# A change to a kernel

A Trainium2 kernel in raw Bass. Each change is traced through the code before it is run; then its result is given, and at the end why.

## The inputs

From the reference program:

~~~python
D_MODEL = 1024
BATCH = 1
SEQ = 256
DEPTH = 1
SB_HEADS = 8
SB_HEAD_DIM = 64
SB_WIDTH = SB_HEADS * SB_HEAD_DIM
SB_BLOCK = 128
POOL_WINDOWS = (2, 4, 8, 16)
POOL_GROUPS = 4
POOL_GROUP_DIM = 64
POOL_WIDTH = POOL_GROUPS * POOL_GROUP_DIM
GM_GROUPS = 4
GM_GROUP_DIM = 64
GM_WIDTH = GM_GROUPS * GM_GROUP_DIM
GM_CHUNK = 128
N_BRANCH = 3
D_FF = 4 * D_MODEL
RMS_EPS = 1e-6
IN_SIZES = (SB_WIDTH, SB_WIDTH, SB_WIDTH, POOL_WIDTH, GM_WIDTH, GM_WIDTH, N_BRANCH * D_MODEL)
D_IN = sum(IN_SIZES)
IN_SPLITS = tuple(int(s) for s in np.cumsum(IN_SIZES)[:-1])
DEPTH_2 = 2
N_MIXERS = 2
N_CONV_LAYERS = (DEPTH_2 + 1) // 2
N_ATTN_LAYERS = DEPTH_2 // 2
N_HEADS = 16
HEAD_DIM = D_MODEL // N_HEADS
MOBA_BLOCK = 256
MOBA_TOP_K = 3
Q_CHUNK = 64
CONV_WIDTH = 31
D_FF_2 = 4 * D_MODEL
N_MOD = 6
EPS = 1e-6
_drawn_inputs = setup_inputs
def setup_inputs(seed=0):
    out = dict(first_inputs(seed))
    for name, value in second_inputs(seed + 1).items():
        if name != "x":
            out[name + "_2"] = value
    return out
def setup_inputs(seed=0):
    import zlib
    import numpy as np
    out = dict(_drawn_inputs(seed))
    spreads = {}
    factors = {'gm_gain': 4.664,
     'b_spatial': 3.01,
     'mix_norm_g_2': 3.805,
     'conv_b_in_2': 8.0,
     'conv_dw_b_2': 8.0,
     'conv_ln_g_2': 4.692,
     'conv_ln_b_2': 8.0,
     'conv_b_out_2': 8.0,
     'attn_q_norm_g_2': 8.0,
     'attn_k_norm_g_2': 8.0}
    for name, (base, spread) in spreads.items():
        noise = np.random.default_rng([zlib.crc32(name.encode()), seed]).standard_normal(out[name].shape)
        drawn = base * np.exp(spread * noise) if base else spread * noise
        out[name] = __import__('jax').numpy.asarray(drawn.astype(out[name].dtype))
    for name, factor in factors.items():
        out[name] = (out[name] * factor).astype(out[name].dtype)
    return out
~~~

## The kernel

This version passes the check below. Parts that the changes do not touch are left out, as marked.

~~~python
from contextlib import ExitStack
import numpy as np
import concourse.bass as bass
from concourse import mybir
ALU = mybir.AluOpType
ACT = mybir.ActivationFunctionType
AX = mybir.AxisListType
F32 = mybir.dt.float32
F32R = mybir.dt.float32r
I32 = mybir.dt.int32
P = 128
SEQ = 256
TT = SEQ // P
D = 1024
KT = D // P
UNIT = 2048
RING = 4
EPS = 1e-6
# ... lines 19 to 22 left out
SB_HEADS = 8
AT_HEADS = 16
TAPS = 31
PAD = TAPS - 1
# ... lines 27 to 32 left out
U_OUT = 25
U_MLP = (29, 73, 121)
# ... lines 35 to 41 stand in the diff
                  ("conv_dw_b", 8), ("conv_ln_g", 8), ("conv_ln_b", 8), ("pool_scale", 2), ("c", 8)):
    PARAMS[_name] = (_at, _n)
# ... lines 44 to 51 stand in the diff
    c[:, C_ID:C_ID + P] = np.eye(P)
    c[:, C_ONE:C_ONE + P] = 1.0
    c[:, C_TRI:C_TRI + P] = i[:, None] > i[None, :]
    c[:, C_M01:C_M01 + P] = i[:, None] < i[None, :]
    c[:, C_KEEP:C_KEEP + P] = i[:, None] <= i[None, :]
    c[:, C_NEG:C_NEG + P] = np.where(i[:, None] < i[None, :], 0.0, NEG)
# ... lines 58 to 64 stand in the diff
        inv[HD * (g % 2):HD * (g % 2) + HD, g // 2] = 1.0 / np.minimum(t, float(w))
    return c, inv.reshape(P, 2 * SEQ)
def build_kernel(nc, x, w_in, w_pool, pool_scale, gm_gain, w_spatial, b_spatial, w_br_sb, w_br_pool,
# ... lines 68 to 73 left out
    with ctx:
# ... lines 75 to 81 left out
        def area(name, n):
            start = size[0]
            size[0] += n
            def at(tile, offset, shape, dt=F32):
                assert offset + nbytes(shape) <= n, (name, tile)
                return nc.alloc_sbuf_tensor_at(tile, shape, dt, offset=start + offset)
            return at
# ... lines 89 to 91 left out
        X = place("X", [P, TT, D])
        hTh = place("hTh", [P, KT, SEQ], F32R)
        hTl = place("hTl", [P, KT, SEQ], F32R)
        hid_area = area("hid", 16384)
        cst = place("cst", [P, C_END])
        pcol = place("pcol", [P, N_PCOL])
        modT = place("modT", [P, 96])
        cond = place("cond", [P, 16])
        stat = place("stat", [P, 352])
        zero_r = place("zero_r", [P, P], F32R)
        qk_gain = place("qk_gain", [P, 2])
# ... lines 103 to 109 stand in the diff
        ada_raw = ada_area("ada_raw", 0, [P, 2, 4, 512])
        ada_acc = acc_area("ada_acc", 0, [P, 512])
# ... lines 112 to 115 left out
        diag_n = big("diag_n", 0, [P, TT, P])
        junk_act = big("junk_act", 1024, [P, TT, 2, 512])
        junk_dve = big("junk_dve", 9216, [P, 512])
        y_tmp = big("y_tmp", 12288, [P, D])
# ... lines 120 to 126 stand in the diff
        kT = big("kT", 28672, [P, 4, SEQ])
        gv_sq = big("gv_sq", 16384, [P, SEQ])
# ... lines 129 to 136 left out
        pa = row_area("pa", 4224, [P, 2, 16 + SEQ])
        pb = row_area("pb", 6400, [P, 2, 16 + SEQ])
# ... lines 139 to 150 stand in the diff
        aS = hid_area("aS", 0, [P, 4, 2, 384])
        aT = big("aT", 24576, [P, 2, 2, 384])
        qT2 = ada_area("qT2", 0, [P, KT, SEQ])
        kT2 = ada_area("kT2", 8192, [P, KT, SEQ])
        ps = ctx.enter_context(nc.psum_tensor("ps", [P, 8, 512], F32))
        ident = cst[:, C_ID:C_ID + P]
        ones = cst[:, C_ONE:C_ONE + P]
        tri = cst[:, C_TRI:C_TRI + P]
        m01 = cst[:, C_M01:C_M01 + P]
# ... lines 160 to 165 stand in the diff
        def sem(name):
            return ctx.enter_context(nc.semaphore(name))
# ... lines 168 to 170 left out
        used = sem("used")
        ada_landed = [sem(f"ada_landed{i}") for i in range(2)]
        ada_step = sem("ada_step")
# ... lines 174 to 177 left out
        par_in = [sem("par_in_first"), sem("par_in_rest")]
# ... lines 179 to 197 left out
        diag_ok = sem("diag_ok")
# ... lines 199 to 202 left out
        hT_lo = sem("hT_lo")
# ... lines 204 to 219 left out
        z_done = sem("z_done")
# ... lines 221 to 232 left out
        two_merged = sem("two_merged")
        merged = sem("merged")
# ... lines 235 to 246 stand in the diff
        cs_sig = sem("cs_sig")
        cs_y = sem("cs_y")
# ... lines 249 to 276 left out
        def pool_step(pool, u):
            n, slot = u + RING, u % RING
            pool.wait_ge(hi_made, n + 1)
            pool.wait_ge(lo_made, n)
            nc.gpsimd.tensor_tensor(lo[:, slot], raw[:, slot], hi[:, slot].bitcast(F32),
                                    ALU.subtract).then_inc(lo_made, 1)
        def act_step(act, u, j=None):
            act.wait_ge(used, u + 1)
            if not isinstance(u, int) or u + RING < N_UNITS:
                split_hi(act, u + RING, slot_of(u, j))
        def dve_step(dve, u, j=None, turn=False):
            if not isinstance(u, int) or u + RING < N_UNITS:
                split_lo(dve, u + RING, slot_of(u, j), turn)
        def slot_of(u, j):
            return (u if j is None else j) % RING
        def load(sp, n, src, j=None):
            slot = slot_of(n, j)
            if not isinstance(n, int) or n >= RING:
                sp.wait_ge(lo_made, n - (RING - 1))
            dst = raw[:, slot].rearrange("p (k n) -> p k n", k=src.shape[1])
            sp.dma_start(dst, src).then_inc(raw_landed[slot], 16)
        def rows3(w):
            return w.rearrange("(k p) n -> p k n", p=P)
        def unit_w(pe, u, j, act_h, act_l, k0, bank, first, nk=4, half=None):
# ... lines 301 to 304 left out
            for k4 in range(0, nk, 4):
                if k4 and half is not None:
                    pe.wait_ge(*half)
                for ct in range(UNIT // nk // P):
                    o = ps[:, bank + ct // 2, (ct % 2) * SEQ:(ct % 2 + 1) * SEQ]
                    c = slice(ct * P, (ct + 1) * P)
                    for k in range(k4, k4 + 4):
                        mm(pe, o, wh[:, k, c], act_h[:, k0 + k], first and k == 0 and ct % 2 == 0)
                        mm(pe, o, wh[:, k, c], act_l[:, k0 + k])
                        last = mm(pe, o, wl[:, k, c], act_h[:, k0 + k])
# ... lines 315 to 321 stand in the diff
            wl = lo[:, slot].rearrange("p (k n) -> p k n", k=nk)
            parts = UNIT // nk // cols
            for tt in range(TT):
                t = slice(tt * P, (tt + 1) * P)
                for c in range(parts):
# ... lines 327 to 332 stand in the diff
                if final and tt == 0:
                    last.then_inc(tile0_done, 1)
            last.then_inc(used, 1)
        def transposes(pe, src, ready, diag=None):
# ... lines 337 to 349 left out
        def hT_act(act, fill, b, scale, bias, mod=None):
            if mod is None:
                for k in range(KT):
                    act.wait_ge(tr_done, 4 * fill + k // 2 + 1)
                    nc.scalar.activation(hTh[:, k], tr_bank(k), ACT.Identity, bias=bias(k),
                                         scale=scale(k)).then_inc(hT_hi, 1)
                return
            for f in (0, 2):
                act.wait_ge(tr_done, 4 * fill + f + 1)
                for k in (2 * f, 2 * f + 1):
                    nc.scalar.activation(whole[:, k], tr_bank(k), ACT.Identity, bias=bias(k),
                                         scale=scale(k)).then_inc(whole_act, 1)
# ... lines 362 to 367 left out
        def hT_dve(dve, fill, b, scale, bias, mod=None):
# ... lines 369 to 392 left out
        def link(dve, ins):
            links["dve"] += 1
            ins.then_inc(dve_chain, 1)
            dve.wait_ge(dve_chain, links["dve"])
        def link_act(act, ins):
            links["act"] += 1
            ins.then_inc(act_chain, 1)
            act.wait_ge(act_chain, links["act"])
# ... lines 401 to 404 left out
        def rsqrt(dve, y, ss, v, a, n, ss2=None):
            if ss2 is None:
                link(dve, nc.vector.tensor_scalar(a, ss, 1.0 / n, EPS, ALU.mult, ALU.add))
            else:
                link(dve, nc.vector.scalar_tensor_tensor(out=a, in0=ss, scalar=EPS, in1=ss2, op0=ALU.add,
                                                         op1=ALU.add))
            nc.vector.tensor_scalar(y.bitcast(I32), a.bitcast(I32), 1, None,
                                    ALU.logical_shift_right).then_inc(dve_chain, 1)
            links["dve"] += 1
            link(dve, nc.vector.tensor_scalar(v, a, -0.5, None, ALU.mult))
            link(dve, nc.vector.tensor_scalar(y.bitcast(I32), y.bitcast(I32), -1.0, RSQRT_MAGIC,
                                              ALU.mult, ALU.add))
            for _ in range(3):
                link(dve, nc.vector.tensor_tensor(a, y, y, ALU.mult))
                link(dve, nc.vector.tensor_tensor(a, a, v, ALU.mult))
                link(dve, nc.vector.scalar_tensor_tensor(out=y, in0=a, scalar=1.5, in1=y, op0=ALU.add,
                                                         op1=ALU.mult))
        N_SS, N_Y, N_A, N_V = stat[:, 0:2], stat[:, 8:10], stat[:, 16:18], stat[:, 24:26]
        LN_EXP, SIGMOIDS = "natural_log_exp_and_others", "sigmoid_and_others"
        def halves(t, tt):
            return t[:, tt, 0:512], t[:, tt, 512:D]
        def ss_col(post, c, tt=0, n=1):
            at = 4 * post + 2 * c + tt
            return stat[:, at:at + n]
        def rstd_col(post, tt=0, n=1):
            at = 8 + 2 * post + tt
            return stat[:, at:at + n]
        def rstd(dve, post, tt=0, n=1):
# ... lines 433 to 457 left out
        def norm_act(act, norm, fill, b, free, scale, bias, mod=None, before=None):
# ... lines 459 to 485 left out
        def diagonals_dve(dve):
            i2, y2 = ident.unsqueeze(1).broadcast_to([P, TT, P]), rstd_col(0, 0, TT).unsqueeze(2)
            nc.vector.tensor_tensor(diag_n[:], i2, y2.broadcast_to([P, TT, P]), ALU.mult).then_inc(diag_ok, 1)
# ... lines 489 to 493 left out
        def norm_dve(dve, norm):
            if norm == 0:
                dve.wait_ge(x_in, 16)
            else:
                dve.wait_ge(x_ver, 2 * norm)
            square_last(dve)
            dve.wait_ge(ss_act, 3 * norm + 3)
            rstd_fast(dve, NORM_ROOT[norm], 0, 0, TT)
            diagonals_dve(dve)
        def dve_inc(s, n=1):
            nc.vector.sem_inc(s, n)
# ... lines 505 to 507 left out
        def norm_pe(pe, norm):
            if norm == 4:
                pe.wait_ge(row_kept, 2)
            stay_warm((16, 34, 36, 14, 14, 14)[norm])
            transposes(pe, lambda tt, k: X[:, tt, k * P:(k + 1) * P],
                       [(diag_ok, norm + 1 + (norm > 2))] * 2, diag_n)
        def y_bank(tt, c):
            return ps[:, 2 * tt + c]
        def y_half(tt, c):
            return halves((y_tmp, sqr)[tt][:].unsqueeze(1), 0)[c]
        def y_ready(eng, which, last, tt, c):
            if c == 0:
                eng.wait_ge(used, last)
            elif tt == 0:
                eng.wait_ge(tile0_done, which + 1)
            else:
                eng.wait_ge(used, last + 1)
        QUARTERS = ((0, 0), (1, 0), (0, 1), (1, 1))
        def post_act(act, which, last):
            nc.scalar.preload_act_table_set(LN_EXP)
            for tt, c in QUARTERS:
# ... lines 529 to 531 left out
                nc.scalar.activation(junk_act[:, tt, c], y_bank(tt, c), ACT.Square,
                                     scale=D ** -0.5, accum_out=ss_col(1, c, tt)).then_inc(ss_post, 1)
# ... lines 534 to 548 left out
        def gated_dve(dve, which, last, row, norm=True):
            for tt, c in QUARTERS:
# ... lines 551 to 553 left out
                ins = nc.vector.tensor_tensor(x, x, y, ALU.add)
# ... lines 555 to 561 left out
        def gate_row(pe, layer, i):
            pe.wait_ge(ada_kept, (10, 18, 18, 24)[2 * layer + i] + 1)
            for k in range(KT):
                m = layer * 48 + (2, 5)[i] * 8 + k
                last = nc.tensor.matmul(ps[:, 6 + k // 4, (k % 4) * P:(k % 4 + 1) * P],
                                        modT[:, m:m + 1].broadcast_to([P, P]), ident,
                                        start=True, stop=True)
            last.then_inc(row_bc, 1)
        def keep_row(act, layer, i):
            act.wait_ge(row_bc, 2 * layer + i + 1)
            nc.scalar.activation((row_a, row_b)[i][:], pair(6).rearrange("p b n -> p (b n)"),
                                 ACT.Copy).then_inc(row_kept, 1)
        def hid(t, c):
            return t[:, 4 * (c % 2):4 * (c % 2) + 4]
        def mlp_pe(pe, m):
            u0 = U_MLP[m]
            pe.wait_ge(hT_lo, 8 * (2, 5, 8)[m] + 4)
            unit_w(pe, u0, None, hTh, hTl, 0, 4, True)
            pe.wait_ge(hT_lo, 8 * (2, 5, 8)[m] + 8)
            unit_w(pe, u0 + 1, None, hTh, hTl, 4, 4, False)
# ... lines 582 to 587 stand in the diff
                unit_w(pe, u, j, hTh, hTl, 0, 4, True)
# ... lines 589 to 639 left out
            def square(chunk, free):
                pool.wait_ge(relu_done, chunk + 1)
                if free:
                    pool.wait_ge(hid_lo, chunk)
                nc.gpsimd.tensor_tensor(sqr[:], relu[:], relu[:], ALU.mult).then_inc(sq_done, 1)
# ... lines 645 to 650 left out
        ADA_TAIL = ((9, 0, 9), (17, 0, 11), (23, 1, 11))
# ... lines 652 to 718 left out
        def mlp_sp(sp, m, w1, w2, ada_free):
            u0 = U_MLP[m]
            v1, v2 = rows3(w1), rows3(w2)
            def first(n, j, c, h):
                load(sp, n, v1[:, 4 * h:4 * h + 4, bass.ds(c * 512, 512)], j)
            def second(n, j, c, h):
                load(sp, n, v2[:, bass.ds(c * 4, 4), h * 512:h * 512 + 512], j)
            for h in range(2):
                first(u0 + h, u0 + h, 0, h)
            for h in range(2):
                first(u0 + 2 + h, u0 + 2 + h, 1, h)
            sp.wait_ge(*ada_free)
            for h in range(2):
                ada_load(sp, ADA_HEAD[m], h)
            for h in range(2):
                second(u0 + 4 + h, u0 + 4 + h, 0, h)
            with nc.sync.Fori(0, 3, 1) as i:
                n, s = 8 * i + (u0 + 6), u0 + 6
                for j in range(8):
                    c = 2 * i + (2, 1, 3, 2)[j // 2]
                    (first, second)[j // 2 % 2](n + j, s + j, c, j % 2)
                    if m < 2 and j % 2 == 0:
                        ada_load(sp, ada_loop(m, i)[j // 4], j // 2 % 2)
            for h in range(2):
                second(u0 + 30 + h, u0 + 30 + h, 7, h)
                ada_load(sp, ADA_TAIL[m], h)
# ... lines 745 to 755 left out
            return mod_shift(layer, vec + 1, k)
# ... lines 757 to 769 stand in the diff
                                           in1=csg[:, k % 2, 0], op0=ALU.add, op1=ALU.mult).then_inc(cs_y, 1)
        def conv_lo(dve, k):
            dve.wait_ge(cs_y, k + 1)
            dve.wait_ge(hT_hi, 32 + k + 1)
            nc.vector.tensor_tensor(hTl[:, k], cxc[:, k], hTh[:, k].bitcast(F32),
                                    ALU.subtract).then_inc(hT_lo, 1)
        def chunk_bank(g):
            return 2 * (g % 2)
# ... lines 778 to 783 left out
        def _(sp):
            sp.dma_start(X[:], x.rearrange("a (t p) d -> p (a t) d", p=P)).then_inc(x_in, 16)
# ... lines 786 to 794 stand in the diff
                sp.dma_start(gm_row[:], row(gm_gain[0])).then_inc(misc_in, 16)
# ... lines 796 to 805 left out
            for c in range(4):
                for h in range(2):
                    load(sp, 2 * c + h, win[:, 4 * h:4 * h + 4, 512 * c:512 * c + 512])
                    if c == 0 and h == 0:
                        sp.wait_ge(par_in[0], 16 * N_PAR_DMAS[0])
# ... lines 811 to 826 left out
            def square(first, w):
                for c in range(2):
# ... lines 829 to 841 stand in the diff
                         rows3(attn_w_qkv_2[0])[:, 4 * h:4 * h + 4, 512 * c:512 * c + 512])
# ... lines 843 to 851 left out
        def _(pe):
            pe.wait_ge(par_in[0], 16 * N_PAR_DMAS[0])
            pe.wait_ge(cst_in, 16)
            nc.tensor.transpose(ps[:, 0, 0:N_MISC], prow[0:N_MISC, 0], ident[0:N_MISC, 0:N_MISC]).then_inc(
                par_tr, 1)
# ... lines 857 to 864 stand in the diff
            for c, bank in ((0, 0), (1, 2)):
                if c == 0:
                    pe.wait_ge(hT_lo, 4)
                unit_w(pe, 2 * c, None, hTh, hTl, 0, bank, True)
                if c == 0:
                    pe.wait_ge(hT_lo, 8)
# ... lines 871 to 881 left out
            unit_x(pe, U_GV, None, hTh, hTl, 0, lambda tt, c: ps[:, 2, tt * SEQ:(tt + 1) * SEQ],
                   True, nk=8, cols=SEQ)
# ... lines 884 to 950 left out
            pe.wait_ge(br_done, 2)
            unit_x(pe, U_BR + 3, None, hidh, hidl, 6, lambda tt, c: ps[:, 2 * c + tt], True, nk=2)
            transposes(pe, lambda tt, k: gate[:, k // 4, tt, (k % 4) * P:(k % 4 + 1) * P],
                       [(merged, 1), (merged, 2)])
            def square(first, b, whole=False):
                for c in range(2):
                    for h in range(2):
                        if c == 0:
# ... lines 959 to 1006 stand in the diff
            def qkv(c, between=lambda: None):
                if c >= 2:
                    pe.wait_ge(qk_kept, c - 1)
                for h in range(2):
                    if c == 0:
                        pe.wait_ge(hT_lo, 48 + 4 * h + 4)
# ... lines 1013 to 1016 left out
            def qk_transposes(src, first):
                pe.wait_ge(qk_n, 1 + first // 4)
                for f in range(4):
                    if first + f >= 2:
                        pe.wait_ge(qk_T, first + f - 1)
# ... lines 1022 to 1080 left out
        def _(act):
# ... lines 1082 to 1150 left out
            for k in range(2):
                nc.scalar.activation(hidh[:, 4 + k], ps[:, 5, k * SEQ:(k + 1) * SEQ], ACT.Copy,
                                     scale=par("pool_scale", k)).then_inc(o_hi, 1)
# ... lines 1154 to 1158 left out
            act.wait_ge(used, U_BR)
# ... lines 1160 to 1165 left out
            post_act(act, 1, U_MLP[0] + 31)
            def mod_norm(norm, fill, b, free, layer, vec):
# ... lines 1168 to 1208 stand in the diff
                    act.wait_ge(cs_y, k)
                    nc.scalar.activation(hTh[:, k - 1], cxc[:, k - 1], ACT.Copy).then_inc(hT_hi, 1)
# ... lines 1211 to 1215 left out
            def keep_qkv(c, between=lambda: None):
# ... lines 1217 to 1220 left out
                if c < 4:
                    if c:
                        act.wait_ge(qk_ss, c)
                    nc.scalar.activation(qsq[:], pair(chunk_bank(c)), ACT.Square).then_inc(qk_sq, 1)
                nc.scalar.activation(dst[:, :, (c % 2) * 512:(c % 2 + 1) * 512], pair(chunk_bank(c)),
                                     ACT.Copy).then_inc(qk_kept, 1)
            def keep_T(dst, i, first):
                for f in range(4):
                    act.wait_ge(qk_tr, first + f + 1)
                    nc.scalar.activation(dst[:, 2 * f:2 * f + 2].rearrange("p k n -> p (k n)"),
                                         ps[:, 6 + f % 2], ACT.Copy,
                                         scale=qk_gain[:, i:i + 1]).then_inc(qk_T, 1)
# ... lines 1233 to 1263 left out
        def _(dve):
            nc.vector.sem_inc(ada_step, 8)
# ... lines 1266 to 1269 left out
            nc.vector.tensor_copy(pcol[:, 0:N_MISC], ps[:, 0, 0:N_MISC]).then_inc(par_ok, 1)
# ... lines 1271 to 1277 left out
            for u in range(8):
                if u in (2, 3, 5, 6):
                    ada_unit(dve, *((0, 0), (0, 1), (), (1, 0), (1, 1))[u - 2])
# ... lines 1281 to 1288 stand in the diff
                if u == 4:
                    ada_keep(dve, ADA_IN[0])
                if u == 3:
                    dve.wait_ge(used, 4)
# ... lines 1293 to 1370 left out
            for c in range(2):
                dve.wait_ge(used, U_BR + c + 1)
# ... lines 1373 to 1376 left out
            dve.wait_ge(used, U_BR + 3)
# ... lines 1378 to 1381 left out
            dve.wait_ge(used, U_BR + 4)
            for c in range(2):
# ... lines 1384 to 1386 left out
                nc.vector.tensor_tensor(gate[:, c], gate[:, c], g, ALU.add).then_inc(merged, 1)
            hT_dve(dve, 1, 1, None, None)
            for u in range(U_BR + 2, U_OUT):
                dve_step(dve, u)
            for u in range(U_OUT, U_OUT + 2):
                dve_step(dve, u)
            dve.wait_ge(row_a_in, 16)
# ... lines 1394 to 1399 stand in the diff
            def mod_scales(layer, vec):
# ... lines 1401 to 1410 left out
            post_dve(dve, 1, U_MLP[0] + 31, row_b)
# ... lines 1412 to 1461 stand in the diff
                if k >= 2:
# ... lines 1463 to 1538 left out
        def _(pool):
# ... lines 1540 to 1546 left out
            src = pp
            for g, w in enumerate(WINDOWS):
# ... lines 1549 to 1554 left out
                src = dst
            nc.gpsimd.tensor_tensor(pp[:, :, 16:], pool_mean[:], pp[:, :, 16:],
                                    ALU.subtract).then_inc(pool_in, 1)
            for c in range(2):
                pool.wait_ge(product_ok, c + 1)
                nc.gpsimd.tensor_tensor(gate[:, c], gate[:, c], gate[:, 2 + c], ALU.add).then_inc(two_merged, 1)
            pool.wait_ge(o_lo, 8)
            pool.dma_start(row_a[:], row(g_mix_post[0])).then_inc(row_a_in, 16)
# ... lines 1563 to 1570 stand in the diff
            link_pool(pool, nc.gpsimd.tensor_tensor(row_c[:], row_c[:], row_a[:], ALU.mult))
# ... lines 1572 to 1605 left out
~~~

## The check

Each version is built for the chip and then run in the instruction-level simulator with its race detector on. The run must end, and the outputs must be finite and agree with the reference within bounds. A version can fail by a data race, a semaphore race, a deadlock, NaN or inf, wrong values, a read of memory that it has not written, or a refusal by the build. The simulator fills memory that was never written with NaN and refuses most reads of bytes that still belong to an earlier tile.

## Change 1, to the kernel above

~~~diff
--- before.py
+++ after.py
@@ -35,7 +35,7 @@
 U_CIN, U_COUT = 61, 69
 U_QKV, U_WO = 105, 117
 N_UNITS = 153
-C_ID, C_ONE, C_TRI, C_M01, C_KEEP, C_NEG, C_DIST, C_END = 0, 128, 256, 384, 512, 640, 768, 1152
+C_ID, C_ONE, C_TRI, C_M01, C_KEEP, C_NEG, C_DIST, C_SEL, C_END = 0, 128, 256, 384, 512, 640, 768, 1152, 1184
 PARAMS = {}
 _at = 0
 for _name, _n in (("g_mix_pre", 8), ("g_ff_pre", 8), ("mix_g", 16), ("mlp_g", 16), ("conv_b_in", 16),
@@ -44,8 +44,14 @@
     _at += _n
 N_MISC = _at
 PARAMS["ada_b"] = (128, 96)
-PARAMS["conv_dw"] = (256, TAPS * KT)
-N_PCOL = 256 + TAPS * KT
+TAP_GROUPS = 8
+CH = 32
+STRIPS = P // CH
+N_CH = D // CH
+PARAMS["conv_dw"] = (256, TAP_GROUPS * N_CH)
+N_PCOL = 256 + TAP_GROUPS * N_CH
+U_COLS = PAD + SEQ + 2
+REP_COLS = 4 * (TAP_GROUPS - 1) + SEQ
 def shape_constants():
     c = np.zeros((P, C_END), np.float32)
     i = np.arange(P)
@@ -58,7 +64,8 @@
     near = np.where(i[None, :] <= i[:, None], i[None, :] - i[:, None], FAR)
     c[:, C_DIST:C_DIST + P] = near
     c[:, C_DIST + P:C_DIST + 2 * P] = i[None, :] - i[:, None] - P
-    c[:, C_DIST + 2 * P:] = near
+    c[:, C_DIST + 2 * P:C_SEL] = near
+    c[:, C_SEL:] = i[:, None] % CH == np.arange(CH)[None, :]
     inv = np.zeros((P, 2, SEQ), np.float32)
     t = np.arange(SEQ) + 1.0
     for g, w in enumerate(WINDOWS):
@@ -103,7 +110,7 @@
         ada_area = area("ada", 16384)
         row_area = area("rows", 12288)
         acc_area = area("acc", 2048)
-        big = area("big", 33792)
+        big = area("big", 33600)
         assert size[0] <= nc.sbuf_usable_end
         hidh = hid_area("hidh", 0, [P, 8, SEQ], F32R)
         hidl = hid_area("hidl", 8192, [P, 8, SEQ], F32R)
@@ -120,7 +127,8 @@
         relu = big("relu", 16384, [P, 4 * SEQ])
         sqr = big("sqr", 20480, [P, 4 * SEQ])
         whole = big("whole", 24576, [P, KT, SEQ])
-        prow = big("prow", 16384, [P, 4, P])
+        prow = big("prow", 16384, [P, 2, P])
+        dwrow = big("dwrow", 24576, [P, 2, P])
         wsrow = big("wsrow", 18432, [P, 4, P])
         gate = big("gate", 0, [P, 6, TT, 512])
         qT = big("qT", 24576, [P, 4, SEQ])
@@ -139,12 +147,17 @@
         gu = row_area("gu", 8576, [P, 2, SEQ])
         bsp = row_area("bsp", 10624, [P, 2, P])
         inv = big("inv", 22528, [P, 2, SEQ])
-        u_pad = big("u_pad", 0, [P, KT, PAD + SEQ])
-        cacc = big("cacc", 9152, [P, KT, SEQ])
-        cxc = big("cxc", 17344, [P, KT, SEQ])
-        csg = big("csg", 25536, [P, 2, 2, SEQ])
-        cmean = big("cmean", 29632, [P, SEQ])
-        dw_diag = ada_area("dw_diag", 0, [P, TAPS, P])
+        u_pad = big("u_pad", 0, [P, 2, 2, U_COLS])
+        taps4 = big("taps4", 4608, [P, 3, 2, STRIPS, REP_COLS])
+        cmean = big("cmean", 32064, [P, SEQ])
+        cacc = hid_area("cacc", 0, [P, KT, SEQ])
+        cxc = hid_area("cxc", 8192, [P, KT, SEQ])
+        cvar = hid_area("cvar", 14336, [P, SEQ])
+        ctmp = hid_area("ctmp", 15360, [P, SEQ])
+        csg = row_area("csg", 4096, [P, 2, 2, SEQ])
+        cshift = acc_area("cshift", 0, [P, SEQ])
+        crstd = acc_area("crstd", 1024, [P, SEQ])
+        dw_sel = ada_area("dw_sel", 0, [P, 2, TAP_GROUPS, 2 * STRIPS, CH])
         Qs = big("Qs", 0, [P, TT, D])
         Ks = big("Ks", 8192, [P, TT, D])
         Vs = big("Vs", 16384, [P, TT, D])
@@ -160,6 +173,7 @@
         keep = cst[:, C_KEEP:C_KEEP + P]
         neg = cst[:, C_NEG:C_NEG + P]
         dist = cst[:, C_DIST:C_DIST + 3 * P]
+        sel = cst[:, C_SEL:C_SEL + CH]
         def par(name, j=0, n=1):
             at = PARAMS[name][0] + j
             return pcol[:, at:at + n]
@@ -235,12 +249,19 @@
         pad_ok = sem("pad_ok")
         glu_sig = sem("glu_sig")
         u_ok = sem("u_ok")
-        conv_tap = sem("conv_tap")
-        diag_made = sem("diag_made")
-        diag_used = sem("diag_used")
+        dw_in = sem("dw_in")
+        dw_tr = sem("dw_tr")
+        dw_ok = sem("dw_ok")
+        taps_landed = [sem(f"taps_landed{i}") for i in range(3)]
+        sel_made = sem("sel_made")
+        conv_pe = sem("conv_pe")
         conv_kept = sem("conv_kept")
+        first_sum = sem("first_sum")
+        first_mean = sem("first_mean")
+        var_ok = sem("var_ok")
+        shift_ok = sem("shift_ok")
+        ln_guess = sem("ln_guess")
         cs_sum = sem("cs_sum")
-        cs_rstd = sem("cs_rstd")
         cs_sq = sem("cs_sq")
         cs_xc = sem("cs_xc")
         cs_ln = sem("cs_ln")
@@ -315,7 +336,7 @@
             last.then_inc(used, 1)
         def mm(pe, o, lhs, rhs, start=False):
             return nc.tensor.matmul(o, lhs, rhs, start=start, stop=False, skip_group_check=True)
-        def unit_x(pe, u, j, act_h, act_l, k0, outs, first, nk=4, cols=512, final=False):
+        def unit_x(pe, u, j, act_h, act_l, k0, outs, first, nk=4, cols=512, final=False, need=None):
             slot = slot_of(u, j)
             pe.wait_ge(lo_made, u + 1)
             wh = hi[:, slot].rearrange("p (k n) -> p k n", k=nk)
@@ -327,6 +348,8 @@
                     o = outs(tt, c)
                     n = slice(c * cols, (c + 1) * cols)
                     for k in range(nk):
+                        if need is not None and tt == 0 and c == 0:
+                            pe.wait_ge(hT_lo, need + k0 + k + 1)
                         mm(pe, o, act_h[:, k0 + k, t], wh[:, k, n], first and k == 0)
                         mm(pe, o, act_l[:, k0 + k, t], wh[:, k, n])
                         last = mm(pe, o, act_h[:, k0 + k, t], wl[:, k, n])
@@ -582,6 +605,8 @@
             for b in range(4):
                 nc.tensor.matmul(ps[:, b, 0:2], zero_r[:], zero_r[:, 0:2], start=True, stop=False,
                                  skip_group_check=True)
+            if m == 0:
+                pe.wait_ge(dw_ok, 1)
             ada_sum(pe, ADA_HEAD[m][0])
             def first(c, u, j, chunk):
                 pe.wait_ge(relu_done, chunk)
@@ -757,13 +782,13 @@
         PAR_SRC = (("g_mix_pre", g_mix_pre), ("g_ff_pre", g_ff_pre), ("mix_g", mix_norm_g_2),
                    ("mlp_g", mlp_norm_g_2), ("conv_b_in", conv_b_in_2), ("conv_dw_b", conv_dw_b_2),
                    ("conv_ln_g", conv_ln_g_2), ("conv_ln_b", conv_ln_b_2), ("pool_scale", pool_scale),
-                   ("c", c_2), ("ada_b", ada_b_2), ("conv_dw", conv_dw_2))
-        N_PAR_DMAS = (len(PAR_SRC) - 2, 4)
+                   ("c", c_2), ("ada_b", ada_b_2))
+        N_PAR_DMAS = (len(PAR_SRC) - 1, 2)
         N_MISC_DMAS = 10
-        CONV_PE = (5, 6, 7)
-        CONV_ROUNDS = ((0, 1), (2, 3), (4,))
-        GLU_AFTER = {(0, 13): 1, (0, 26): 2, (1, 8): 3}
-        PAR_REST = ((0, 96), (96, 124), (220, 124))
+        CHUNKS = 4
+        N_TAP_DMAS = STRIPS * STRIPS
+        def taps_in(c):
+            return taps_landed[c % 3], 16 * N_TAP_DMAS * (c // 3 + 1)
         def conv_silu(dve, k):
             dve.wait_ge(cs_sig, k + 1)
             nc.vector.scalar_tensor_tensor(out=cxc[:, k], in0=cxc[:, k], scalar=par("conv_ln_b", k),
@@ -786,9 +811,6 @@
             sp.dma_start(cst[:], consts).then_inc(cst_in, 16)
             def parameter_loads():
                 sp.dma_start(prow[0:96, 1], ada_b_2.rearrange("a (k p) -> (a k) p", p=P)).then_inc(par_in[1], 16)
-                v = conv_dw_2.rearrange("a t (k p) -> (a t k) p", p=P)
-                for g in range(2):
-                    sp.dma_start(prow[0:124, 2 + g], v[124 * g:124 * g + 124]).then_inc(par_in[1], 16)
                 sp.dma_start(wsrow[:], w_spatial[0].rearrange("g t p -> t g p")).then_inc(par_in[1], 16)
             def misc_loads():
                 sp.dma_start(inv[:], inv_count).then_inc(misc_in, 16)
@@ -829,13 +851,39 @@
                     for h in range(2):
                         load(sp, first + 2 * c + h, rows3(w)[:, 4 * h:4 * h + 4, 512 * c:512 * c + 512])
             square(U_OUT, w_out[0])
+            sp.wait_ge(z_done, SB_HEADS)
+            for q in range(TAP_GROUPS):
+                n = min(4, TAPS - 4 * q)
+                r = CH * (q % 4)
+                sp.dma_start(dwrow[r:r + CH, q // 4, 0:CH * n].rearrange("g (s c) -> g s c", c=CH),
+                             conv_dw_2[0, 4 * q:4 * q + n].rearrange("s (g c) -> g s c", c=CH)).then_inc(dw_in, 16)
             mlp_sp(sp, 0, w_ff_in[0], w_ff_out[0], (o_lo, 8))
+            def cin(c, h):
+                load(sp, U_CIN + 2 * c + h,
+                     rows3(conv_w_in_2[0])[:, :, D * h + SEQ * c:D * h + SEQ * c + SEQ])
+            def cout(c, h):
+                load(sp, U_COUT + 2 * h + c, rows3(conv_w_out_2[0])[:, 4 * h:4 * h + 4, 512 * c:512 * c + 512])
+            def spread(c):
+                sp.wait_ge(u_ok, 2 * c + 2)
+                if c == 3:
+                    sp.wait_ge(conv_pe, 1)
+                for j in range(STRIPS):
+                    for t in range(4):
+                        sp.dma_start(taps4[CH * t:CH * t + CH, c % 3, :, j, :],
+                                     u_pad[CH * j:CH * j + CH, c % 2, :, t:t + REP_COLS]).then_inc(
+                                         taps_landed[c % 3], 16)
             for c in range(4):
                 for h in range(2):
-                    load(sp, U_CIN + 2 * c + h,
-                         rows3(conv_w_in_2[0])[:, :, D * h + SEQ * c:D * h + SEQ * c + SEQ])
-            square(U_COUT, conv_w_out_2[0])
-            mlp_sp(sp, 1, mlp_w1_2[0], mlp_w2_2[0], (diag_used, TAPS * len(CONV_PE)))
+                    cin(c, h)
+            spread(0)
+            for c in range(2):
+                cout(c, 0)
+            spread(1)
+            for c in range(2):
+                cout(c, 1)
+            spread(2)
+            spread(3)
+            mlp_sp(sp, 1, mlp_w1_2[0], mlp_w2_2[0], (conv_pe, CHUNKS))
             for c in range(6):
                 for h in range(2):
                     load(sp, U_QKV + 2 * c + h,
@@ -857,8 +905,7 @@
             norm_pe(pe, 0)
             def other_parameters():
                 pe.wait_ge(par_in[1], 16 * N_PAR_DMAS[1])
-                for g, (at, n) in enumerate(PAR_REST):
-                    nc.tensor.transpose(ps[:, 7, at:at + n], prow[0:n, 1 + g], ident[0:n, 0:n])
+                nc.tensor.transpose(ps[:, 7, 0:96], prow[0:96, 1], ident[0:96, 0:96])
                 for g in range(4):
                     last = nc.tensor.transpose(ps[:, 6, g * P:(g + 1) * P], wsrow[:, g], ident)
                 last.then_inc(par_tr, 1)
@@ -959,48 +1006,66 @@
                             pe.wait_ge(hT_lo, 8 * b + (8 if whole else 4 * h + 4))
                         unit_x(pe, first + 2 * c + h, None, hTh, hTl, 4 * h,
                                lambda tt, _, c=c: y_bank(tt, c), h == 0, final=c == 1 and h == 1)
+            def square_by_rows(first, b):
+                for h in range(2):
+                    for c in range(2):
+                        unit_x(pe, first + 2 * h + c, None, hTh, hTl, 4 * h,
+                               lambda tt, _, c=c: y_bank(tt, c), h == 0, final=c == 1 and h == 1,
+                               need=8 * b if c == 0 else None)
             square(U_OUT, 1)
+            pe.wait_ge(dw_in, 16 * TAP_GROUPS)
+            for g in range(2):
+                last = nc.tensor.transpose(ps[:, 6, g * P:(g + 1) * P], dwrow[:, g], ident)
+            last.then_inc(dw_tr, 1)
             norm_pe(pe, 1)
             mlp_pe(pe, 0)
-            norm_pe(pe, 2)
-            pe.wait_ge(hT_lo, 28)
-            for c in range(4):
+            def conv_in(c):
                 if c >= 2:
                     pe.wait_ge(u_ok, 2 * (c - 1))
                 for h in range(2):
                     unit_w(pe, U_CIN + 2 * c + h, None, hTh, hTl, 0, chunk_bank(c) + h, True, nk=8,
                            half=(hT_lo, 32) if c == h == 0 else None)
-                if c == 0:
-                    gate_row(pe, 0, 0)
+            def conv(c):
+                pe.wait_ge(sel_made, c + 1)
+                pe.wait_ge(*taps_in(c))
+                for kk in range(2):
+                    for q in range(TAP_GROUPS):
+                        for j in range(STRIPS):
+                            last = mm(pe, ps[CH * j:CH * j + CH, 4 + c, kk * SEQ:(kk + 1) * SEQ],
+                                      dw_sel[:, c % 2, q, STRIPS * kk + j],
+                                      taps4[:, c % 3, kk, j, 4 * q:4 * q + SEQ], q == 0)
+                last.then_inc(conv_pe, 1)
+            def moments(c):
+                for k in (2 * c, 2 * c + 1):
+                    pe.wait_ge(cs_xc, k + 1)
+                    mm(pe, ps[:, 4, 0:SEQ], ones, cacc[:, k], k == 0)
+                for k in (2 * c, 2 * c + 1):
+                    pe.wait_ge(cs_sq, k + 1)
+                    last = mm(pe, ps[:, 4, SEQ:2 * SEQ], ones, cxc[:, k])
+                return last
+            norm_pe(pe, 2)
+            pe.wait_ge(hT_lo, 28)
+            conv_in(0)
+            gate_row(pe, 0, 0)
+            conv_in(1)
+            conv_in(2)
+            conv(0)
+            conv_in(3)
+            pe.wait_ge(conv_kept, 2)
+            for k in range(2):
+                last = mm(pe, ps[:, 4, 0:SEQ], ones, cacc[:, k], k == 0)
+            last.then_inc(first_sum, 1)
+            conv(1)
+            pe.wait_ge(first_mean, 1)
+            moments(0)
             pe.wait_ge(row_kept, 1)
-            for i, k in enumerate(CONV_PE):
-                pe.wait_ge(u_ok, k + 1)
-                for t in range(TAPS):
-                    pe.wait_ge(diag_made, TAPS * i + t + 1)
-                    mm(pe, ps[:, 4 + i, 0:SEQ], dw_diag[:, t], u_pad[:, k, t:t + SEQ],
-                       t == 0).then_inc(diag_used, 1)
-            for i, k in enumerate((0, 1, 2, 3, 5, 6, 4, 7)):
-                if k in CONV_PE:
-                    pe.wait_ge(conv_kept, k - 4)
-                elif k == 0:
-                    pe.wait_ge(conv_tap, 4 * TAPS)
-                elif k == 4:
-                    pe.wait_ge(conv_tap, 5 * TAPS + 1)
-                last = mm(pe, ps[:, 7, 0:SEQ], ones, cacc[:, k], i == 0)
-            last.then_inc(cs_sum, 1)
-            for k in range(KT):
-                pe.wait_ge(cs_sq, k + 1)
-                for tt in range(TT):
-                    last = mm(pe, ps[:, 4, tt:tt + 1], cacc[:, k, tt * P:(tt + 1) * P], ones[:, 0:1],
-                              k == 0 and tt == 0)
-            last.then_inc(cs_sum, 1)
-            pe.wait_ge(diag_ok, 3 + 1)
-            for tt in range(TT):
-                last = nc.tensor.matmul(ps[:, 5, tt * P:(tt + 1) * P], ones, diag_n[:, tt], start=True,
-                                        stop=True)
-            last.then_inc(cs_rstd, 1)
+            conv(2)
+            moments(1)
+            conv(3)
+            moments(2)
+            moments(3).then_inc(cs_sum, 1)
             stay_warm(18)
-            square(U_COUT, 4)
+            square_by_rows(U_COUT, 4)
             norm_pe(pe, 3)
             mlp_pe(pe, 1)
             norm_pe(pe, 4)
@@ -1168,41 +1233,43 @@
                 act.wait_ge(mod_ok, norm - 1)
                 norm_act(act, norm, fill, b, free, lambda k: mod_scale(layer, vec, k),
                          lambda k: mod_shift(layer, vec, k), mod=norm - 2)
-            def tap_diagonal(act, i, t):
-                at = t * KT + CONV_PE[i]
-                nc.scalar.activation(dw_diag[:, t], ident, ACT.Copy,
-                                     scale=par("conv_dw", at)).then_inc(diag_made, 1)
             mod_norm(2, 3, 3, U_CIN, 0, 0)
             nc.scalar.preload_act_table_set(SIGMOIDS)
             for c in range(4):
-                for h in range(2):
-                    act_step(act, U_CIN + 2 * c + h)
+                act_step(act, U_CIN + 2 * c)
+                act.wait_ge(used, U_CIN + 2 * c + 2)
                 for i in range(2):
                     if c >= 2:
                         act.wait_ge(u_ok, 2 * (c - 2) + i + 1)
                     nc.scalar.activation(csg[:, c % 2, i], ps[:, chunk_bank(c) + 1, i * SEQ:(i + 1) * SEQ],
                                          ACT.Sigmoid, bias=par("conv_b_in", 8 + 2 * c + i)).then_inc(glu_sig, 1)
+                act_step(act, U_CIN + 2 * c + 1)
                 if c == 0:
                     keep_row(act, 0, 0)
-                    act.wait_ge(ada_step, 8 + 8 * (ADA_TAIL[0][0] + 1))
-                    for t in range(TAPS):
-                        tap_diagonal(act, 0, t)
-            for i in range(len(CONV_PE)):
-                if i + 1 < len(CONV_PE):
-                    for t in range(TAPS):
-                        act.wait_ge(diag_used, TAPS * i + t + 1)
-                        tap_diagonal(act, i + 1, t)
-                act.wait_ge(diag_used, TAPS * (i + 1))
-                k = CONV_PE[i]
-                nc.scalar.activation(cacc[:, k], ps[:, 4 + i, 0:SEQ], ACT.Identity,
-                                     bias=par("conv_dw_b", k)).then_inc(conv_kept, 1)
+                if c == 2:
+                    act.wait_ge(conv_pe, 1)
+                    for k in range(2):
+                        nc.scalar.activation(cacc[:, k], ps[:, 4, k * SEQ:(k + 1) * SEQ], ACT.Identity,
+                                             bias=par("conv_dw_b", k)).then_inc(conv_kept, 1)
+            nc.scalar.preload_act_table_set(LN_EXP)
+            act.wait_ge(first_sum, 1)
+            nc.scalar.activation(cmean[:], ps[:, 4, 0:SEQ], ACT.Copy, scale=1.0 / SEQ).then_inc(first_mean, 1)
             for k in range(KT):
                 act.wait_ge(cs_xc, k + 1)
-                act.wait_ge(cs_sum, 1)
-                nc.scalar.activation(cacc[:, k], cxc[:, k], ACT.Square).then_inc(cs_sq, 1)
+                nc.scalar.activation(cxc[:, k], cacc[:, k], ACT.Square).then_inc(cs_sq, 1)
+            act.wait_ge(cs_sum, 1)
+            act.wait_ge(var_ok, 1)
+            nc.scalar.activation(ctmp[:], ps[:, 4, 0:SEQ], ACT.Square, scale=1.0 / D).then_inc(shift_ok, 1)
+            nc.scalar.activation(cshift[:], ps[:, 4, 0:SEQ], ACT.Copy, scale=1.0 / D).then_inc(shift_ok, 1)
+            act.wait_ge(var_ok, 2)
+            link_act(act, nc.scalar.activation(crstd[:], cvar[:], ACT.Ln))
+            nc.scalar.activation(crstd[:], crstd[:], ACT.Exp, scale=-0.5).then_inc(ln_guess, 1)
+            nc.scalar.preload_act_table_set(SIGMOIDS)
             for k in range(KT + 1):
                 if k < KT:
                     act.wait_ge(cs_ln, k + 1)
+                    if k >= 2:
+                        act.wait_ge(cs_y, k - 1)
                     nc.scalar.activation(csg[:, k % 2, 0], cxc[:, k], ACT.Sigmoid,
                                          bias=par("conv_ln_b", k)).then_inc(cs_sig, 1)
                 if k:
@@ -1281,8 +1348,7 @@
                 dve_step(dve, u)
                 if u == 0:
                     dve.wait_ge(par_tr, 2)
-                    for at, n, to in ((0, 96, 128), (96, 248, 256)):
-                        link(dve, nc.vector.tensor_copy(pcol[:, to:to + n], ps[:, 7, at:at + n]))
+                    link(dve, nc.vector.tensor_copy(pcol[:, 128:224], ps[:, 7, 0:96]))
                     k4 = keep.unsqueeze(1).broadcast_to([P, 4, P])
                     nc.vector.tensor_tensor(wsT[:], ps[:, 6].rearrange("p (g n) -> p g n", g=4), k4,
                                             ALU.mult).then_inc(par_ok, 1)
@@ -1394,6 +1460,13 @@
             post_dve(dve, 0, U_OUT + 3, row_a)
             norm_dve(dve, 1)
             hT_dve(dve, 2, 2, lambda k: par("g_ff_pre", k), None)
+            dve.wait_ge(dw_tr, 1)
+            link(dve, nc.vector.tensor_copy(par("conv_dw", 0, TAP_GROUPS * N_CH), ps[:, 6, 0:TAP_GROUPS * N_CH]))
+            at, n = PARAMS["conv_dw"]
+            for r in range(4 * TAP_GROUPS - 1, 4 * TAP_GROUPS):
+                q = CH * (r % 4)
+                link(dve, nc.vector.memset(pcol[q:q + CH, at + n - N_CH:at + n], 0.0))
+            dve_inc(dw_ok)
             late_steps(dve, U_OUT + 3, ADA_HEAD[0])
             mlp_dve(dve, 0)
             dve.wait_ge(row_b_in, 16)
@@ -1412,50 +1485,56 @@
             norm_dve(dve, 2)
             mod_hT(3, 3, 0, 0, U_MLP[0] + 31)
             dve.wait_ge(tr_done, 16)
-            link(dve, nc.vector.memset(u_pad[:, :, 0:PAD], 0.0))
+            link(dve, nc.vector.memset(u_pad[:, :, :, 0:PAD], 0.0))
+            link(dve, nc.vector.memset(u_pad[:, :, :, PAD + SEQ:], 0.0))
             def glu(c):
+                if c >= 2:
+                    dve.wait_ge(*taps_in(c - 2))
                 for i in range(2):
                     dve.wait_ge(glu_sig, 2 * c + i + 1)
                     nc.vector.scalar_tensor_tensor(
-                        out=u_pad[:, 2 * c + i, PAD:], in0=ps[:, chunk_bank(c), i * SEQ:(i + 1) * SEQ],
+                        out=u_pad[:, c % 2, i, PAD:PAD + SEQ],
+                        in0=ps[:, chunk_bank(c), i * SEQ:(i + 1) * SEQ],
                         scalar=par("conv_b_in", 2 * c + i), in1=csg[:, c % 2, i], op0=ALU.add,
                         op1=ALU.mult).then_inc(u_ok, 1)
-            glu(0)
-            taps = 0
-            for n, tiles in enumerate(CONV_ROUNDS):
-                dve.wait_ge(u_ok, tiles[-1] + 1)
-                for t in range(TAPS):
-                    for k in tiles:
-                        odd = len(tiles) == 1 and t % 2
-                        acc = cxc[:, k] if odd else cacc[:, k]
-                        w, src = par("conv_dw", t * KT + k), u_pad[:, k, t:t + SEQ]
-                        if t == 0:
-                            ins = nc.vector.tensor_scalar(acc, src, w, par("conv_dw_b", k), ALU.mult,
-                                                          ALU.add)
-                        elif odd and t == 1:
-                            ins = nc.vector.tensor_scalar(acc, src, w, None, ALU.mult)
-                        else:
-                            dve.wait_ge(conv_tap, taps - 1)
-                            ins = nc.vector.scalar_tensor_tensor(out=acc, in0=src, scalar=w, in1=acc,
-                                                                 op0=ALU.mult, op1=ALU.add)
-                        ins.then_inc(conv_tap, 1)
-                        taps += 1
-                    if (n, t) in GLU_AFTER:
-                        glu(GLU_AFTER[n, t])
-            dve.wait_ge(conv_tap, taps)
-            nc.vector.tensor_tensor(cacc[:, 4], cacc[:, 4], cxc[:, 4], ALU.add).then_inc(conv_tap, 1)
+            for c in range(CHUNKS):
+                dve_step(dve, U_CIN + 2 * c)
+                glu(c)
+                dve_step(dve, U_CIN + 2 * c + 1)
+            dve.wait_ge(first_mean, 1)
+            for k in range(KT):
+                if k < 2:
+                    nc.vector.tensor_tensor(cacc[:, k], cacc[:, k], cmean[:], ALU.subtract).then_inc(cs_xc, 1)
+                else:
+                    dve.wait_ge(conv_pe, k // 2 + 1)
+                    nc.vector.scalar_tensor_tensor(
+                        out=cacc[:, k], in0=ps[:, 4 + k // 2, (k % 2) * SEQ:(k % 2 + 1) * SEQ],
+                        scalar=par("conv_dw_b", k), in1=cmean[:], op0=ALU.add,
+                        op1=ALU.subtract).then_inc(cs_xc, 1)
             dve.wait_ge(cs_sum, 1)
-            link(dve, nc.vector.tensor_scalar(cmean[:], ps[:, 7, 0:SEQ], 1.0 / D, None, ALU.mult))
-            for k in range(KT):
-                nc.vector.tensor_tensor(cxc[:, k], cacc[:, k], cmean[:], ALU.subtract).then_inc(cs_xc, 1)
-            dve.wait_ge(cs_sum, 2)
-            rsqrt(dve, rstd_col(0, 0, TT), ps[:, 4, 0:TT], stat[:, 24:26], stat[:, 16:18], D)
-            diagonals_dve(dve)
-            dve.wait_ge(cs_rstd, 1)
+            nc.vector.tensor_scalar(cvar[:], ps[:, 4, SEQ:2 * SEQ], 1.0 / D, EPS, ALU.mult,
+                                    ALU.add).then_inc(var_ok, 1)
+            dve.wait_ge(var_ok, 1)
+            dve.wait_ge(shift_ok, 1)
+            nc.vector.tensor_tensor(cvar[:], cvar[:], ctmp[:], ALU.subtract).then_inc(var_ok, 1)
+            dve.wait_ge(shift_ok, 2)
+            for k in range(2):
+                nc.vector.tensor_tensor(cacc[:, k], cacc[:, k], cshift[:], ALU.subtract).then_inc(cs_xc, 1)
+            dve.wait_ge(var_ok, 2)
+            dve.wait_ge(ln_guess, 1)
+            link(dve, nc.vector.tensor_tensor(ctmp[:], crstd[:], crstd[:], ALU.mult))
+            link(dve, nc.vector.scalar_tensor_tensor(out=ctmp[:], in0=ctmp[:], scalar=-0.5, in1=cvar[:],
+                                                     op0=ALU.mult, op1=ALU.mult))
+            link(dve, nc.vector.scalar_tensor_tensor(out=crstd[:], in0=ctmp[:], scalar=1.5, in1=crstd[:],
+                                                     op0=ALU.add, op1=ALU.mult))
             for k in range(KT + 2):
                 if k < KT:
-                    nc.vector.scalar_tensor_tensor(out=cxc[:, k], in0=cxc[:, k],
-                                                   scalar=par("conv_ln_g", k), in1=ps[:, 5, 0:SEQ],
+                    if k + 2 < KT:
+                        nc.vector.tensor_tensor(cacc[:, k + 2], cacc[:, k + 2], cshift[:],
+                                                ALU.subtract).then_inc(cs_xc, 1)
+                    dve.wait_ge(cs_xc, KT + k + 1)
+                    nc.vector.scalar_tensor_tensor(out=cxc[:, k], in0=cacc[:, k],
+                                                   scalar=par("conv_ln_g", k), in1=crstd[:],
                                                    op0=ALU.mult, op1=ALU.mult).then_inc(cs_ln, 1)
                 if 1 <= k <= KT:
                     conv_silu(dve, k - 1)
@@ -1563,8 +1642,16 @@
             pool.dma_start(row_b[:], row(g_ff_post[0])).then_inc(row_b_in, 16)
             pool.dma_start(row_c[:], row(conv_b_out_2[0])).then_inc(row_c_in, 16)
             mlp_pool(pool, 0)
-            for u in range(U_CIN, U_CIN + 8):
-                pool_step(pool, u)
+            pool.wait_ge(dw_ok, 1)
+            pool.wait_ge(ada_step, 8 + 8 * (ADA_TAIL[0][0] + 1))
+            dw = par("conv_dw", 0, TAP_GROUPS * N_CH).rearrange("p (q g) -> p q g", q=TAP_GROUPS)
+            s4 = sel.unsqueeze(1).unsqueeze(1).broadcast_to([P, TAP_GROUPS, 2 * STRIPS, CH])
+            for c in range(CHUNKS):
+                if c >= 2:
+                    pool.wait_ge(conv_pe, c - 1)
+                g = slice(2 * STRIPS * c, 2 * STRIPS * (c + 1))
+                w = dw[:, :, g].unsqueeze(3).broadcast_to([P, TAP_GROUPS, 2 * STRIPS, CH])
+                nc.gpsimd.tensor_tensor(dw_sel[:, c % 2], s4, w, ALU.mult).then_inc(sel_made, 1)
             pool.wait_ge(row_kept, 1)
             pool.wait_ge(row_c_in, 16)
             pool.wait_ge(tr_done, 16)
~~~

### Trace

1. The hunks in order.
 - Constants: C_SEL adds 32 columns; `conv_dw` becomes 256 columns; new TAP_GROUPS, CH, STRIPS, U_COLS=288, REP_COLS=284.
 - `shape_constants`: fills C_SEL.
 - Areas: `big` is 33600; `prow` shrinks; new `dwrow`, `taps4`, `cvar`, `ctmp`, `cshift`, `crstd`, `dw_sel`; `u_pad` is reshaped; `cacc`, `cxc`, `csg`, `cmean` are moved.
 - Semaphores: `dw_in`, `dw_tr`, `dw_ok`, `taps_landed`, `sel_made`, `conv_pe` and the layer-norm set are added.
 - `unit_x` gains `need`; `mlp_pe` waits `dw_ok` for m=0.
 - SP: `dwrow` loads, `spread`, reordered output weights.
 - PE: transposes of `dwrow` into bank 6, `conv`, `moments`, `square_by_rows`.
 - ACT: new sigmoid order, squares, Ln/Exp.
 - DVE: copy of bank 6 to `pcol`, memset, `glu`, layer norm.
 - Pool: builds `dw_sel`.

2. Space. cst grows by 128 bytes and pcol by 8*4=32, while `big` shrinks by 192, so the total falls by 32. `u_pad` is 2*2*288*4=4608. `taps4` is 3*2*4*284*4=27264, ending at 31872; `cmean` sits at 32064..33088. The printed big tiles `kT` and `whole` end at 32768, below 33600. `dw_sel` is 2*8*8*32*4=16384, exactly the ada area. The sum closes.

3. Loading `dwrow`. For q=0, rows 0..31 of slot 0 take four taps; for q=7, n=3, rows 96..127 of slot 1 take columns 0..95. Columns 96..127 there are not loaded. Is that an uninitialised read? Those bytes lie in 24576..25600, formerly `qT` (24576..28672), so they were written, though by an earlier tile, which does not by itself settle whether the simulator refuses the read. After the transpose they land on partitions 96..127, columns 224..255, which is what `nc.vector.memset(pcol[q:q + CH, at + n - N_CH:at + n], 0.0)` clears (q=96, columns 480..511), linked after the copy. The loads wait `z_done` 8, after the heads that use `qT`.

4. Index check of the taps. A transposed element sits at partition 32s+c, column 32q+g, matching `par("conv_dw")` as "(q g)". `taps4[32t+c, .., j, col]` = u[32j+c, t+col]; reading `4*q:4*q + SEQ` gives u[col+4q+s]. The last read ends at 284. `u_pad` is read to 3+284=287 of 288, with columns 286..287 memset. Group 8c+4kk+j is channel 128(2c+kk)+32j, as the output wants. The convolution formula is right if `pcol` is right.

5. Who holds bank 6 between the transpose and the copy? PE order is `square(U_OUT, 1)`, then `nc.tensor.transpose(ps[:, 6, g * P:(g + 1) * P], dwrow[:, g], ident)` into columns 0..255, then `norm_pe(pe, 1)`, then `mlp_pe(pe, 0)`. DVE order is `post_dve`, `norm_dve(dve, 1)`, `hT_dve(dve, 2, 2, ...)`, and only then `dve.wait_ge(dw_tr, 1)` and the copy of `ps[:, 6, 0:TAP_GROUPS * N_CH]`. The copy therefore follows the whole of norm 1's fill. The only PE wait on `dw_ok` is inside `mlp_pe`, after `norm_pe(pe, 1)`.

6. Does norm 1's fill write bank 6? The definition of `tr_bank` is left out, so printed waits must place it. A fill is 8 tiles of 256 fp32, with one `tr_done` per pair (`k // 2`): four banks' worth. While k=4..7 may still be unread (only the first half of `hT_lo` waited), PE writes these banks:
 - `unit_w(pe, 2 * c, ..., 0, bank, True)` after `hT_lo` 4: banks 0 and 1.
 - `square(U_OUT, 1)` with h=0, c=0: `y_bank` 0 and 2.
 - `mlp_pe` first unit, bank argument 4: banks 4 and 5.
 So k=4..7 cannot be in 0, 1, 2, 4, 5. Two banks from {3, 6, 7} remain. `norm_pe` for norm 4 waits `row_kept` 2, and `keep_row` reads `pair(6)`, which fits a fill that uses banks 6 and 7. The layout is 4 + k//2, giving k=4,5 bank 6, all 512 columns.

7. Following it. PE writes the tap weights to bank 6 columns 0..255, increments `dw_tr`, then the fill for norm 1 writes X transposes for k=4 over those same columns. PE writes land in issue order. Nothing in PE's queue waits for the copy before that fill, and DVE could not reach the copy earlier, since `hT_dve` needs the fill. On every schedule the copy takes transposed activations of k=4 as convolution taps. The `dw_tr` wait is already satisfied and protects nothing.

8. Would it surface as a race instead? DVE's copy comes after its own fill-2 work, which depends on `tr_done`, so the overwriting transposes are ordered before the read. Later bank 6 writers in the MLP loop come after `pe.wait_ge(dw_ok, 1)`. The two early units stay in banks 4 and 5. The order is fixed, so the result is deterministic and finite.

9. Accumulation. `conv` starts at q==0 for each kk and quadrant; kk=0 finishes before kk=1 clears the quadrant's bits, and the Trainium skill's PSUM page says only bits are cleared, so kk=0's data remains. `moments(0)` restarts bank 4 after `first_mean`; columns 256.. then find clear bits and overwrite. This closes.

10. Slots. `glu(2)` rewrites `u_pad` slot 0 after `taps_in(0)` = 256. `spread(3)` reuses `taps4` slot 0 after `conv_pe` 1, and `taps_in(3)` is 512 on the same semaphore, after the first 256 completed. Pool rewrites `dw_sel` slot 0 after `conv_pe` 1. No gap is found.

11. Progress. Unit 68 needs `lo_made` 65, already made by the prior steps; units 69 and 70 need 66 and 67, made by DVE steps 61 and 62, with `glu(0)` between needing no tap DMA. `spread(0)` then lets `glu(2)` run. No cycle appears.

12. Aliases. `cvar` (14336) and `ctmp` (15360) are `cxc[:, 6]` and `cxc[:, 7]`; they are written after `cs_sum`, when PE has read all squares, and last read by the linked Newton steps before `cxc[:, 6]` is rewritten. The new ACT Ln and Exp run after `var_ok` 2 and are linked.

13. Weighing. The certain fault is bank 6: the tap weights are overwritten before they are copied, with every access ordered. The remaining doubt is the unprinted bank map, strongly constrained by printed waits. The forecast is a completed run with finite but wrong convolution output.

Verdict before the run: it gives wrong values (chance of passing: 15 in 100).

### Result

The version deadlocked.

~~~text
DeadlockException: Deadlock detected!
simulate(): machine quiescent with 56 timeline(s) still parked — deadlock:
  core 0 I-3496: parked on SemWait { wait: SyncWait { sync_type: semaphore, id: 135, ant_name: Some("diag_ok"), wait_mode: sem_ge_imm, wait_value: Some(5), wait_reg: None }, receive_overhead_ns: 29 }
  core 0 I-6156: parked on SemWait { wait: SyncWait { sync_type: semaphore, id: 138, ant_name: Some("tr_done"), wait_mode: sem_ge_imm, wait_value: Some(17), wait_reg: None }, receive_overhead_ns: 8 }
[cut]
~~~

## Trying a fix

The message, which is cut, parks one timeline on `diag_ok` at 5 and another on `tr_done` at 17. `norm_pe` waits for `norm + 1 + (norm > 2)`, which is 5 for norm 3. The added one counted the `diagonals_dve(dve)` call of the old convolution, which the change removed. Norms 0 to 3 now give only 4 increments, so PE never starts fill 4, whose first increment is the 17th. The repair drops that term, which also corrects norms 4 and 5; another `diagonals_dve` would restore work that the change removed. Separately, step 5 shows the `dwrow` transposes preceding norm 1's fill, and step 6 makes that fill's use of bank 6 likely. They therefore move behind the `hT_lo` wait for 24, when the fill has been read.

~~~diff
--- before.py
+++ after.py
@@ -534,5 +534,5 @@
             stay_warm((16, 34, 36, 14, 14, 14)[norm])
             transposes(pe, lambda tt, k: X[:, tt, k * P:(k + 1) * P],
-                       [(diag_ok, norm + 1 + (norm > 2))] * 2, diag_n)
+                       [(diag_ok, norm + 1)] * 2, diag_n)
         def y_bank(tt, c):
             return ps[:, 2 * tt + c]
@@ -602,4 +602,9 @@
             unit_w(pe, u0, None, hTh, hTl, 0, 4, True)
             pe.wait_ge(hT_lo, 8 * (2, 5, 8)[m] + 8)
+            if m == 0:
+                pe.wait_ge(dw_in, 16 * TAP_GROUPS)
+                for g in range(2):
+                    last = nc.tensor.transpose(ps[:, 6, g * P:(g + 1) * P], dwrow[:, g], ident)
+                last.then_inc(dw_tr, 1)
             unit_w(pe, u0 + 1, None, hTh, hTl, 4, 4, False)
             for b in range(4):
@@ -1014,8 +1019,4 @@
                                need=8 * b if c == 0 else None)
             square(U_OUT, 1)
-            pe.wait_ge(dw_in, 16 * TAP_GROUPS)
-            for g in range(2):
-                last = nc.tensor.transpose(ps[:, 6, g * P:(g + 1) * P], dwrow[:, g], ident)
-            last.then_inc(dw_tr, 1)
             norm_pe(pe, 1)
             mlp_pe(pe, 0)
~~~

Each norm now raises `diag_ok` once and PE waits for exactly that count. The moved transposes need `hT_lo` 24 and unit 29, whose low half was made by `dve_step` 25, so DVE's wait on `dw_tr` closes no cycle; `dw_ok` still guards `ada_sum`. The remaining risks are a left-out tile over `dwrow`, another left-out count of `diag_ok`, and wrong values in the layer norm that the deadlock hid. A pass is likelier than not. Chance of passing: 77 in 100.

The patched version passed the check.

The run confirms that `norm + 1` lets the program end with accepted values; the patched version was not run on a chip. The wait's change cures the fault and gives nothing up. Moving the `dwrow` transposes rests on a guess at the left-out bank map. No run tested it alone, so it is not proven. It orders them after norm 1's fill is read, so they no longer go ahead of that fill.

## Why change 1 failed

The rule comes from the code: a threshold on a cumulative semaphore cannot exceed the increments reachable before it. Before the change, the `diagonals_dve(dve)` call in the conv layer norm supplied the extra increment. PE waited for it with `pe.wait_ge(diag_ok, 3 + 1)` before norm 3, so the offset matched. A chip would hang too, as the Trainium skill's page on hangs lists an unsatisfiable semaphore wait as a cause.

The trace in hindsight. No step visited the removed `diagonals_dve(dve)` in the conv layer norm. Step 1 reduced that hunk to "layer norm", and step 11 concluded "No cycle appears" without recounting `diag_ok`.

Step 8's "the result is deterministic and finite" and step 13's "a completed run with finite but wrong convolution output" are false of this version, since the run never ends.

Steps 5 to 7 named another possible fault: bank 6 copied only after norm 1's fill. The bank map there is an inference from printed waits, so step 7's "On every schedule" and step 13's "The certain fault is bank 6" claim more than was shown. The patched version changes both places at once, so its pass does not settle whether the old order of the transposes gives wrong values. The arithmetic of steps 2 and 10 recounts correctly.

To carry over. When a change deletes a call that increments a cumulative semaphore, recount every later threshold on that semaphore, including offsets in unchanged helper functions such as `(norm > 2)`.
